# A change to a kernel

A Trainium2 kernel in Tile for eight cores. Each change is traced through the code before it is run; then its result is given, and at the end why.

## The inputs

From the reference program:

~~~python
D_MODEL = 1024
BATCH = 1
SEQ = 256
DEPTH = 2
HEAD_DIM = 64
N_HEADS = D_MODEL // HEAD_DIM
H_DSA = N_HEADS // 2
H_FOX = N_HEADS - H_DSA
D_LATENT = D_MODEL // 8
H_IDX = 8
D_IDX = 64
TOPK_MAX = 256
Q_BLOCK = 128
D_FF = ((8 * D_MODEL // 3 + 127) // 128) * 128
N_BUCKETS = 32
MAX_DISTANCE = 128
EPS = 1e-6
NEG = -1e30
kernel_name = 'hybrid_dsa_fox_macaron'
_drawn_inputs = setup_float32
def setup_float32(seed: int = 0) -> dict:
    key = jax.random.key(0)
    ks = jax.random.split(key, 20)
    in_width = H_DSA * HEAD_DIM + D_LATENT + H_IDX * D_IDX + D_IDX + H_IDX + 3 * H_FOX * HEAD_DIM + H_FOX
    f32 = jnp.float32
    def nrm(k, shape, fan_in):
        return jax.random.normal(k, shape, f32) * (fan_in ** -0.5)
    def gain(k, shape):
        return 1.0 + 0.05 * jax.random.normal(k, shape, f32)
    return {
        'x': jax.random.normal(ks[0], (BATCH, SEQ, D_MODEL), f32),
        'ffn1_norm': gain(ks[1], (DEPTH, D_MODEL)),
        'ffn1_gate': nrm(ks[2], (DEPTH, D_MODEL, D_FF), D_MODEL),
        'ffn1_up': nrm(ks[3], (DEPTH, D_MODEL, D_FF), D_MODEL),
        'ffn1_down': nrm(ks[4], (DEPTH, D_FF, D_MODEL), D_FF),
        'mix_norm': gain(ks[5], (DEPTH, D_MODEL)),
        'w_in': nrm(ks[6], (DEPTH, D_MODEL, in_width), D_MODEL),
        'b_forget': 2.0 + 3.0 * jax.random.uniform(ks[7], (DEPTH, H_FOX), f32),
        'ckv_norm': gain(ks[8], (DEPTH, D_LATENT)),
        'w_uk': nrm(ks[9], (DEPTH, D_LATENT, H_DSA, HEAD_DIM), D_LATENT),
        'w_uv': nrm(ks[10], (DEPTH, D_LATENT, H_DSA, HEAD_DIM), D_LATENT),
        'w_out': nrm(ks[11], (DEPTH, D_MODEL, D_MODEL), D_MODEL),
        'ffn2_norm': gain(ks[12], (DEPTH, D_MODEL)),
        'ffn2_gate': nrm(ks[13], (DEPTH, D_MODEL, D_FF), D_MODEL),
        'ffn2_up': nrm(ks[14], (DEPTH, D_MODEL, D_FF), D_MODEL),
        'ffn2_down': nrm(ks[15], (DEPTH, D_FF, D_MODEL), D_FF),
        'rel_bias': 0.5 * jax.random.normal(ks[16], (N_BUCKETS, H_DSA), f32),
        'final_norm': gain(ks[17], (D_MODEL,)),
    }
def setup_float32(seed=0):
    import zlib
    import numpy as np
    out = dict(_drawn_inputs(seed))
    spreads = {}
    factors = {}
    for name, (base, spread) in spreads.items():
        noise = np.random.default_rng([zlib.crc32(name.encode()), seed]).standard_normal(out[name].shape)
        drawn = base * np.exp(spread * noise) if base else spread * noise
        out[name] = __import__('jax').numpy.asarray(drawn.astype(out[name].dtype))
    for name, factor in factors.items():
        out[name] = (out[name] * factor).astype(out[name].dtype)
    return out
def setup_inputs():
    return {k: jnp.asarray(v).astype(jnp.bfloat16) for k, v in setup_float32(0).items()}
~~~

## The kernel

This version passes the check below. Parts that the changes do not touch are left out, as marked.

~~~python
import math
import ml_dtypes
import numpy as np
import concourse.bass as bass
from concourse import mybir
dt = mybir.dt
ALU = mybir.AluOpType
ACT = mybir.ActivationFunctionType
AX = mybir.AxisListType
BF, F32 = dt.bfloat16, dt.float32
NCORE = 8
D = 1024
S = 256
L = 2
FF = 2816
FC = FF // NCORE
KC = D // 128
EPS = 1e-6
NEG = -1e30
TAKEN = -3e38
TOPK = 64
GROUPS = [list(range(NCORE))]
# ... lines 23 to 37 left out
def _tables():
    bf = ml_dtypes.bfloat16
# ... lines 40 to 43 left out
    c128[:, 256:384] = np.where(s <= q, 0.0, NEG)
# ... lines 45 to 54 left out
    onehot[32, ~past] = NEG
    t = 128 + 16 * np.arange(8)[:, None, None] + np.arange(16)[None, :, None]
    masks = np.where(np.arange(256)[None, None, :] <= t, 0.0, NEG).astype(np.float32)
    return c128.astype(bf), f32, onehot.astype(bf), masks
def kernel(tc, ins, outs):
    nc = tc.nc
    x, out = ins["x"], outs[0]
    pe, ve, ac, po, sy = nc.tensor, nc.vector, nc.scalar, nc.gpsimd, nc.sync
# ... lines 63 to 67 left out
    pid = sy.partition_id()
    with (
        tc.sbuf_pool(name="const", bufs=1) as cp,
        tc.sbuf_pool(name="weights", bufs=1) as wp,
        tc.sbuf_pool(name="recv", bufs=1) as rp,
        tc.sbuf_pool(name="work", bufs=2) as kp,
        tc.psum_pool(name="psum", bufs=1) as pp,
    ):
        def ctile(shape, dtype, name, pool=cp):
            return pool.tile(shape, dtype, name=name, tag=name)
        def wk(shape, dtype, name, bufs=2):
            return kp.tile(shape, dtype, name=name, tag=name, bufs=bufs)
        BUFS = {"gu": 3, "dn": 2, "m": 3}
        def bank(tag, shape, dtype=F32):
            return pp.tile(shape, dtype, name=tag, tag=tag, bufs=BUFS[tag])
        xo = ctile([16, 2, D], BF, "xo")
        sy.dma_start(out=xo[:], in_=x[0].rearrange("(two p) d -> p two d", two=2)[bass.ds(pid * 16, 16)])
        c128 = ctile([128, 512], BF, "c128")
        sy.dma_start(out=c128[:], in_=c128_d[:, :])
        ident, ones, maskf, selT = c128[:, 0:128], c128[:, 128:256], c128[:, 256:384], c128[0:16, 384:512]
        graw = ctile([56, 128], BF, "graw")
        for i, n in enumerate(("ffn1_norm", "mix_norm", "ffn2_norm")):
            ac.dma_start(out=graw[i * 16 : i * 16 + 16, :], in_=ins[n].rearrange("l (c p) -> (l c) p", p=128))
        ac.dma_start(out=graw[48:56, :], in_=ins["final_norm"].rearrange("(c p) -> c p", p=128))
        gains = ctile([128, 7, KC], F32, "gains")
        f32c = ctile([128, 144], F32, "f32c")
        ac.dma_start(out=f32c[:], in_=f32_d[:, :])
        sel, headsel = f32c[:, 0:16], f32c[0:8, 16:144]
        relw = ctile([33, 31 * 8], BF, "relw")
        po.memset(relw[:], 0.0)
        po.memset(relw[32:33, 120:128], 1.0)
        ac.dma_start(out=relw[0:32, 120:128], in_=ins["rel_bias"][:, :])
# ... lines 100 to 102 left out
        epsd, epsc = ctile([128, 1], F32, "epsd"), ctile([128, 1], F32, "epsc")
        po.memset(epsd[:], D * EPS)
        po.memset(epsc[:], 128 * EPS)
        ac.preload_act_table_set("natural_log_exp_and_others")
# ... lines 107 to 109 left out
        def load(ns, out_, in_):
            with nc.allow_non_contiguous_dma(reason="columns of a weight"):
                chunks.append((ns, sy.dma_start(out=out_, in_=in_)))
        def load_ffn(l, which):
            G = ctile([128, KC * FC + 32], BF, f"G{l}{which}", wp)
            U = ctile([128, KC * FC + 32], BF, f"U{l}{which}", wp)
            Dn = ctile([128, 3, D], BF, f"D{l}{which}", wp)
            po.memset(G[:, KC * FC:], 0.0)
            po.memset(U[:, KC * FC:], 0.0)
            for k in range(0, KC, 4):
                for t, n in ((G, "gate"), (U, "up")):
                    load(
                        1077,
                        t[:, k * FC : (k + 4) * FC].rearrange("p (c f) -> p c f", c=4),
                        ins[f"ffn{which}_{n}"][l].rearrange("(c p) f -> p c f", p=128)[:, k : k + 4, :],
                    )
            dsrc = ins[f"ffn{which}_down"][l]
            load(795, Dn[:, 0, :], dsrc[0:128])
            load(795, Dn[:, 1, :], dsrc[128:256])
            load(596, Dn[0:96, 2, :], dsrc[256:352])
            return G, U, Dn
        def load_mix(l):
            W = {}
            w = ins["w_in"][l].rearrange("(c p) f -> p c f", p=128)
            for n, width in (("qi", 512), ("kw", 72), ("a", 128), ("c", 128), ("g", 192)):
                W[n] = ctile([128, KC, width], BF, f"W{n}{l}", wp)
            po.memset(W["c"][:, :, 0:64], 0.0)
            for k in range(0, KC, 4):
                load(1589, W["qi"][:, k : k + 4, :], w[:, k : k + 4, 640:1152])
            load(820, W["kw"][:], w[:, :, 1152:1224])
            load(728, W["a"][:, :, 0:64], w[:, :, bass.ds(pid * 64, 64)])
            load(728, W["a"][:, :, 64:128], w[:, :, bass.ds(1224 + pid * 64, 64)])
            load(448, W["c"][:, :, 0:1], w[:, :, bass.ds(2760 + pid, 1)])
            load(728, W["c"][:, :, 64:128], w[:, :, bass.ds(1736 + pid * 64, 64)])
            load(1456, W["g"][:, :, 0:128], w[:, :, 512:640])
            load(728, W["g"][:, :, 128:192], w[:, :, bass.ds(2248 + pid * 64, 64)])
            ukr = ctile([128, 128], BF, f"ukr{l}", wp)
            po.memset(ukr[:, 64:128], 0.0)
            load(91, ukr[:, 0:64], ins["w_uk"][l].rearrange("c h d -> c (h d)")[:, bass.ds(pid * 64, 64)])
            bfg = ctile([1, 1], BF, f"bf{l}", wp)
            load(10, bfg[:], ins["b_forget"][l : l + 1, bass.ds(pid, 1)])
            gc = ctile([128, 128], BF, f"gc{l}", wp)
            load(182, gc[:], ins["ckv_norm"][l : l + 1, :].to_broadcast([128, 128]))
            W["uv"] = ctile([128, 512], BF, f"uv{l}", wp)
            load(364, W["uv"][:], ins["w_uv"][l].rearrange("c h d -> c (h d)"))
            W["wo"] = wo = ctile([128, 8, D], BF, f"wo{l}", wp)
            for i in range(2):
                for k in range(0, 8, 4):
                    load(
                        1589,
                        wo[64 * i : 64 * i + 64, k : k + 4],
                        ins["w_out"][l][512 * i + 64 * k : 512 * i + 64 * k + 256].rearrange("(h d) f -> d h f", h=4),
                    )
            def finish():
                pt = bank("m", [128, 128], BF)
                pe.transpose(pt[:], ukr[:], ident)
                W["uk"] = ctile([128, 128], BF, f"uk{l}", wp)
                ve.tensor_copy(W["uk"][0:64, :], pt[0:64, :])
                W["bf"] = ctile([1, 1], F32, f"bff{l}", wp)
                ve.tensor_copy(W["bf"][:], bfg[:])
                W["gc"] = ctile([128, 128], F32, f"gcf{l}", wp)
                ve.tensor_scalar(W["gc"][:], gc[:], math.sqrt(128.0), None, ALU.mult)
            W["finish"] = finish
            return W
        weights = {(0, 1): load_ffn(0, 1)}
        win = ctile([33, 272], BF, "win")
        sy.dma_start(out=win[:], in_=one_d[:, bass.ds(112 - pid * 16, 272)])
        masks = ctile([16, 256], F32, "masks")
        sy.dma_start(out=masks[:], in_=mask_d[bass.ds(pid, 1), :, :].squeeze(0))
        weights[0, "mix"] = load_mix(0)
        upfront = len(chunks)
        weights[0, 2] = load_ffn(0, 2)
        weights[1, 1] = load_ffn(1, 1)
        weights[1, "mix"] = load_mix(1)
        weights[1, 2] = load_ffn(1, 2)
        queue = chunks[upfront:]
        def feed(inst, ns):
            while queue and ns > 0:
                t, d = queue.pop(0)
                ns -= t
                tc.add_manual_dep(
                    d.ins, inst.ins.name, mybir.DependencyInfo(mybir.DependencyClass.Sync, mybir.DependencyReason.DATA),
                    reason="paced load",
                )
        pg_ = bank("m", [128, 56], BF)
        pe.transpose(pg_[:], graw[:], ident[0:56, 0:56])
        ve.tensor_scalar(gains[:].rearrange("p n c -> p (n c)"), pg_[:], 32.0, None, ALU.mult)
        shared = []
        def rbuf(shape, name):
            t = ctile(shape, BF, name, rp)
# ... lines 200 to 209 stand in the diff
                inc = cc.remote_dma_broadcast_einops(dst, src, remote_sem=sem, repeat="R p f -> S p R f")
                cc.wait_inc(sem, inc, acquire=[dst])
            def scatter(dst, src):
# ... lines 213 to 221 stand in the diff
                for c in range(KC):
                    pe.matmul(st[:], ones, sq[:, c, :], start=(c == 0), stop=(c == KC - 1))
                lg = wk([128, 16], F32, "lg")
                ac.activation(lg[:], st[:], ACT.Ln, bias=epsd[:])
                rstd = wk([128, 16], F32, "rstd")
# ... lines 227 to 300 stand in the diff
                ve.tensor_scalar(pn[:, 0:n], p[:, 0:n], rs[:], None, ALU.mult)
                pt = bank("m", [128, 256], BF)
# ... lines 303 to 311 stand in the diff
                tv = lambda a: a.rearrange("p (s t) -> p s t", s=8)
                pq4 = bank("m", [128, 16, 4])
                for j in range(4):
                    for c in range(KC):
                        pe.matmul(pq4[:, :, j], W["qi"][:, c, 128 * j : 128 * j + 128], hn[:, c, :], start=(j == 0 and c == 0), stop=(c == KC - 1), skip_group_check=True)
                pw8 = bank("m", [8, 16])
                for c in range(KC):
                    pe.matmul(pw8[:], W["kw"][:, c, 64:72], hn[:, c, :], start=(c == 0), stop=(c == KC - 1))
                qi = wk([128, 64], BF, "qi")
                ac.copy(qi[:], pq4[:].rearrange("p t j -> p (t j)"))
                z = wk([8, 128], F32, "z")
                ve.tensor_tensor(
                    z[:].rearrange("p (a t j) -> p a t j", a=2, t=16), headsel.rearrange("p (a t j) -> p a t j", a=2, t=16),
                    pw8[:].unsqueeze(1).unsqueeze(3).to_broadcast([8, 2, 16, 4]), ALU.mult,
                )
                pw = bank("m", [128, 1])
# ... lines 328 to 333 stand in the diff
                    if c == 0:
# ... lines 335 to 406 stand in the diff
                FS = wk([128, 8, 16], BF, "FS")
# ... lines 408 to 420 stand in the diff
                ol = wk([128, 128], BF, "ol")
                ve.tensor_copy(ol[:], pol[:])
                po_ = bank("m", [64, 8, 16])
                olv = ol[:].rearrange("c (t h) -> c h t", h=8)
# ... lines 425 to 430 stand in the diff
                        pe.matmul(
                            pw_[:, c, :], W["wo"][:, hh, c * 128 : c * 128 + 128], O[:, hh, :],
                            start=(hh == 0 and c == 0), stop=(hh == 7), skip_group_check=True,
# ... lines 434 to 479 stand in the diff
~~~

## The check

Each version is built for the chip and then run in the instruction-level simulator with its race detector on. The run must end, and the outputs must be finite and agree with the reference within bounds. A version can fail by a data race, a semaphore race, a deadlock, NaN or inf, wrong values, a read of memory that it has not written, or a refusal by the build. The simulator fills memory that was never written with NaN and refuses most reads of bytes that still belong to an earlier tile. Tile gives a tile its slot at its first write; tiles of one tag take their slots in the order in which the code first writes them, while other ready work may be reordered; a deadlock over slots is found when the kernel is built.

## Change 1, to the kernel above

~~~diff
--- before.py
+++ after.py
@@ -200,10 +200,10 @@
             shared.append(t[:])
             return t
         AG = [rbuf([128, 8, 128], f"ag{X}") for X in range(2)]
-        RS = [rbuf([128, 8, 128], f"rs{X}") for X in range(2)]
+        RS = [[rbuf([128, 8, 64], f"rs{X}{b}") for b in range(2)] for X in range(2)]
         QL = [[rbuf([128, 8, 16], f"ql{l}{X}") for X in range(2)] for l in range(L)]
         OB = [[rbuf([128, 8, 16], f"or{l}{X}") for X in range(2)] for l in range(L)]
-        with tc.collective(replica_groups=GROUPS, shared_outs=shared, sems=2 * (1 + 7 * L)) as cc:
+        with tc.collective(replica_groups=GROUPS, shared_outs=shared, sems=2 * (1 + 9 * L)) as cc:
             free = list(cc.sems)
             def gather(dst, src):
                 sem = free.pop()
@@ -213,9 +213,10 @@
                 sem = free.pop()
                 inc = cc.remote_dma_broadcast_einops(dst, src, remote_sem=sem, rearrange="R p S f -> S p R f")
                 cc.wait_inc(sem, inc, acquire=[dst])
-            def norm(h, gain):
-                sq = wk([128, KC, 16], BF, "sq")
-                ac.activation(sq[:], h[:], ACT.Square)
+            def norm_gather(h, gain, X, squares=None):
+                sq = squares or wk([128, KC, 16], BF, "sq")
+                done = 4 if squares else 0
+                ac.activation(sq[:, done:], h[:, done:], ACT.Square)
                 hg = wk([128, KC, 16], F32, "hg")
                 ve.tensor_tensor(hg[:], h[:], gains[:, gain].unsqueeze(2).to_broadcast([128, KC, 16]), ALU.mult)
                 st = bank("m", [128, 16])
@@ -227,74 +228,94 @@
                 ac.activation(rstd[:], lg[:], ACT.Exp, scale=-0.5)
                 hn = wk([128, KC, 16], BF, "hn", 4)
                 ve.tensor_tensor(hn[:], hg[:], rstd[:].unsqueeze(1).to_broadcast([128, KC, 16]), ALU.mult)
-                return hn
-            def norm_gather(h, gain, X):
-                hn = norm(h, gain)
                 gather(AG[X][:], hn[:].rearrange("p c t -> p (c t)"))
                 return hn
             def view(X):
                 return AG[X][:].rearrange("p r (c t) -> p r c t", c=KC)
-            def ffn(h, X, W, budget, by_row=False):
+            def ffn(h, X, W, budget, gain, by_row=False):
                 G, U, Dn = W
                 hv = view(X)
-                rs = RS[X]
                 act = wk([128, 3, 128], BF, "act")
                 gu = [bank("gu", [128, 2, 128]) for _ in range(3)]
-                def project(j, c):
+                def project(j, i, c):
+                    w = (G, U)[i]
                     o = c * FC + j * 128
-                    m = pe.matmul(gu[j][:, 0, :], G[:, o : o + 128], hv[:, :, c, :], start=(c == 0), stop=(c == KC - 1), skip_group_check=True)
-                    pe.matmul(gu[j][:, 1, :], U[:, o : o + 128], hv[:, :, c, :], start=False, stop=(c == KC - 1), skip_group_check=True)
-                    return m
-                if by_row:
-                    for c in range(KC):
-                        for j in range(3):
-                            first = project(j, c)
-                for j in range(3):
-                    if not by_row:
-                        for c in range(KC):
-                            m = project(j, c)
-                            if j == 0 and c == 0:
-                                feed(m, budget)
+                    return pe.matmul(
+                        gu[j][:, i, :], w[:, o : o + 128], hv[:, :, c, :],
+                        start=(i == 0 and c == 0), stop=(c == KC - 1), skip_group_check=True,
+                    )
+                def sigmoid(j):
                     n = 128 if j < 2 else 96
-                    e = wk([128, 128], F32, "e", 3)
+                    e = wk([128, 128], F32, "e", 4)
                     ac.activation(e[0:n], gu[j][0:n, 0, :], ACT.Exp, scale=-1.0)
                     ac.activation(e[0:n], e[0:n], ACT.Ln, bias=1.0)
                     ac.activation(e[0:n], e[0:n], ACT.Exp, scale=-1.0)
-                    s = wk([128, 128], F32, "sg", 3)
-                    ve.tensor_copy(s[0:n], gu[j][0:n, 1, :])
-                    ve.tensor_tensor(s[0:n], s[0:n], gu[j][0:n, 0, :], ALU.mult)
+                    return e
+                def silu_up(j, e):
+                    n = 128 if j < 2 else 96
+                    s = wk([128, 128], F32, "sg", 4)
+                    ve.tensor_tensor(s[0:n], gu[j][0:n, 0, :], gu[j][0:n, 1, :], ALU.mult)
                     ve.tensor_tensor(act[0:n, j, :], s[0:n], e[0:n], ALU.mult)
-                pd = [bank("dn", [128, 4, 128]), bank("dn", [128, 4, 128])]
-                dn = wk([128, 8, KC, 16], BF, "dn")
-                for ks in ((0, 1), (2,)):
-                    for b in range(2):
-                        for k in ks:
-                            n = 128 if k < 2 else 96
-                            for i in range(4):
-                                c = b * 4 + i
-                                pe.matmul(
-                                    pd[b][:, i, :], Dn[0:n, k, c * 128 : c * 128 + 128], act[0:n, k, :],
-                                    start=(k == 0 and i == 0), stop=(k == 2), skip_group_check=True,
-                                )
-                for b, eng in ((0, ve.tensor_copy), (1, ac.copy)):
-                    eng(dn[:].rearrange("p s c t -> p c s t")[:, b * 4 : b * 4 + 4], pd[b][:].rearrange("p c (s t) -> p c s t", s=8))
-                scatter(rs[:], dn[:].rearrange("p s c t -> p s (c t)"))
-                ps = bank("m", [128, 128])
-                for r in range(8):
-                    m = pe.matmul(ps[:], ident, rs[:, r, :], start=(r == 0), stop=(r == 7))
-                    if r == 0:
-                        feed(m, budget)
+                e = {}
+                steps = [(0, 0), (0, 1), (1, 0), (2, 0), (1, 1), (2, 1)]
+                if by_row:
+                    for c in range(KC):
+                        for j, i in steps:
+                            project(j, i, c)
+                for k, (j, i) in enumerate(steps):
+                    if k in (2, 4):
+                        yield
+                    if not by_row:
+                        for c in range(KC):
+                            m = project(j, i, c)
+                        if k == 0:
+                            feed(m, budget)
+                    if i == 0:
+                        e[j] = sigmoid(j)
+                    else:
+                        silu_up(j, e[j])
+                yield
+                for b in range(2):
+                    pd = bank("dn", [128, 4, 128])
+                    for k in range(3):
+                        n = 128 if k < 2 else 96
+                        for i in range(4):
+                            c = b * 4 + i
+                            pe.matmul(
+                                pd[:, i, :], Dn[0:n, k, c * 128 : c * 128 + 128], act[0:n, k, :],
+                                start=(k == 0 and i == 0), stop=(k == 2), skip_group_check=True,
+                            )
+                    dn = wk([128, 8, 4, 16], BF, "dn", 3)
+                    for i, eng in ((0, ac.copy), (2, ve.tensor_copy)):
+                        eng(dn[:].rearrange("p s c t -> p c s t")[:, i : i + 2], pd[:, i : i + 2, :].rearrange("p c (s t) -> p c s t", s=8))
+                    scatter(RS[X][b][:], dn[:].rearrange("p s c t -> p s (c t)"))
+                yield
                 hn = wk([128, KC, 16], F32, "h", 4)
-                ve.scalar_tensor_tensor(
-                    hn[:].rearrange("p c t -> p (c t)"), ps[:], 0.5, h[:].rearrange("p c t -> p (c t)"), ALU.mult, ALU.add
-                )
-                return hn
-            def softmax_t(pl, n, name):
+                sq = wk([128, KC, 16], BF, "sq")
+                for b in range(2):
+                    ps = bank("m", [128, 64])
+                    for r in range(8):
+                        m = pe.matmul(ps[:], ident, RS[X][b][:, r, :], start=(r == 0), stop=(r == 7))
+                        if r == 0 and b == 1:
+                            feed(m, budget)
+                    part = slice(4 * b, 4 * b + 4)
+                    ve.scalar_tensor_tensor(
+                        hn[:, part].rearrange("p c t -> p (c t)"), ps[:], 0.5, h[:, part].rearrange("p c t -> p (c t)"), ALU.mult, ALU.add
+                    )
+                    if b == 0:
+                        ac.activation(sq[:, 0:4], hn[:, 0:4], ACT.Square)
+                        yield
+                hb = norm_gather(hn, gain, X, sq)
+                yield
+                return hn, hb
+            def softmax_t(pl, n, name, copy, pauses):
                 nm = wk([128, 1], F32, name + "nm")
                 ve.tensor_reduce(nm[:], pl[:, 0:n], AX.X, ALU.max, negate=True)
                 p = wk([128, 256], BF, name + "p")
                 sm = wk([128, 1], F32, name + "sm")
                 ac.activation(p[:, 0:n], pl[:, 0:n], ACT.Exp, bias=nm[:], accum_out=sm[:])
+                if pauses:
+                    yield
                 rs = wk([128, 1], F32, name + "rs")
                 ve.reciprocal(rs[:], sm[:])
                 pn = wk([128, 256], BF, name + "pn")
@@ -303,9 +324,9 @@
                 for k in range(n // 128):
                     pe.transpose(pt[:, k * 128 : k * 128 + 128], pn[:, k * 128 : k * 128 + 128], ident)
                 ps = wk([128, 256], BF, name + "pt")
-                ve.tensor_copy(ps[:, 0:n], pt[:, 0:n])
+                copy(ps[:, 0:n], pt[:, 0:n])
                 return ps
-            def mix(h, hn, W, kv, X, l):
+            def mix(h, hn, W, kv, X, l, gain):
                 n = 128 * (X + 1)
                 cols = slice(X * 128, X * 128 + 128)
                 hv = view(X)
@@ -328,6 +349,7 @@
                 pe.matmul(pw[:], z[:], one8[:], start=True, stop=True)
                 wcol = wk([128, 1], F32, "wcol")
                 ac.copy(wcol[:], pw[:])
+                yield
                 pk = bank("m", [72, 128])
                 for c in range(KC):
                     m = pe.matmul(pk[:], W["kw"][:, c, :], hv[:, :, c, :], start=(c == 0), stop=(c == KC - 1))
@@ -335,72 +357,82 @@
                         feed(m, 2200)
                 ve.tensor_copy(kv["ki"][0:64, cols], pk[0:64, :])
                 ac.copy(kv["ki"][64:128, cols], pk[0:64, :])
+                pa = bank("gu", [128, 128])
+                for c in range(KC):
+                    pe.matmul(pa[:], W["a"][:, c, :], hv[:, :, c, :], start=(c == 0), stop=(c == KC - 1))
                 prel = bank("m", [128, 256])
                 for a in range(2):
                     hp = slice(64 * a, 64 * a + 64)
                     pe.matmul(prel[hp, 0:n], qi[hp, :], kv["ki"][hp, 0:n], start=True, stop=True)
                 rw = wk([128, 256], F32, "rw")
                 ve.tensor_scalar(rw[:, 0:n], prel[:, 0:n], 0.0, wcol[:], ALU.max, ALU.mult)
+                hc = wk([128, KC, 128], BF, "hc")
+                ve.tensor_copy(hc[:].rearrange("p c (r t) -> p c r t", r=8), hv.rearrange("p r c t -> p c r t"))
+                qa = wk([128, 128], BF, "qa")
+                ac.mul(qa[:], pa[:], 0.125)
+                pc = bank("gu", [128, 128])
+                for c in range(KC):
+                    pe.matmul(pc[:], W["c"][:, c, :], hv[:, :, c, :], start=(c == 0), stop=(c == KC - 1))
                 psc = bank("m", [16, 256])
                 pe.matmul(psc[:, 0:n], sel, rw[:, 0:n], start=True, stop=True)
                 work = wk([16, 256], F32, "work")
                 ve.tensor_tensor(work[:, 0:n], psc[:, 0:n], masks[:, 256 - n : 256], ALU.add)
-                pa = bank("gu", [128, 128])
-                for c in range(KC):
-                    pe.matmul(pa[:], W["a"][:, c, :], hv[:, :, c, :], start=(c == 0), stop=(c == KC - 1))
-                pc = bank("gu", [128, 128])
-                for c in range(KC):
-                    pe.matmul(pc[:], W["c"][:, c, :], hv[:, :, c, :], start=(c == 0), stop=(c == KC - 1))
-                qa = wk([128, 128], BF, "qa")
-                ac.mul(qa[:], pa[:], 0.125)
                 pl = bank("gu", [128, 128])
                 pe.matmul(pl[:], W["uk"][0:64, :], qa[0:64, :], start=True, stop=True)
                 QS = wk([128, 8, 16], BF, "QS")
                 ac.copy(QS[:], tv(pl[:]))
                 scatter(QL[l][X][:], QS[:])
+                m8 = wk([16, 8], F32, "m8")
+                def top8(rounds):
+                    for r in range(rounds):
+                        ve.max(m8[:], work[:, 0:n])
+                        m = ve.match_replace(work[:, 0:n], m8[:], work[:, 0:n], TAKEN)
+                    feed(m, 1000)
+                yield
                 ac.copy(kv["fk"][64:128, cols], pc[64:128, :])
-                fm = wk([1, 128], F32, "fm")
-                ve.tensor_scalar(fm[:], pc[0:1, :], W["bf"][:], 0.0, ALU.add, ALU.min)
                 fa = wk([1, 128], F32, "fa")
                 ac.activation(fa[:], pc[0:1, :], ACT.Abs, bias=W["bf"][:])
                 fe = wk([1, 128], F32, "fe")
                 ac.activation(fe[:], fa[:], ACT.Exp, scale=-1.0)
                 fl = wk([1, 128], F32, "fl")
                 ac.activation(fl[:], fe[:], ACT.Ln, bias=1.0)
+                fm = wk([1, 128], F32, "fm")
+                ve.tensor_scalar(fm[:], pc[0:1, :], W["bf"][:], 0.0, ALU.add, ALU.min)
+                top8(1)
+                pgc = bank("dn", [128, 192])
+                for c in range(KC):
+                    pe.matmul(pgc[:], hc[:, c, :], W["g"][:, c, :], start=(c == 0), stop=(c == KC - 1))
+                junk = wk([128, 128], BF, "junk")
+                ss = wk([128, 1], F32, "ss")
+                ac.activation(junk[:], pgc[:, 0:128], ACT.Square, accum_out=ss[:])
+                rc, lc = wk([128, 1], F32, "rc"), wk([128, 1], F32, "lc")
+                ac.activation(lc[:], ss[:], ACT.Ln, bias=epsc[:])
+                ac.activation(rc[:], lc[:], ACT.Exp, scale=-0.5)
+                ac.copy(kv["v"][:, X, :], pgc[:, 128:192])
                 lf = wk([1, 128], F32, "lf")
                 ve.tensor_tensor(lf[:], fm[:], fl[:], ALU.subtract)
                 init = 0.0 if X == 0 else kv["cum"][0:1, 127:128]
                 ve.tensor_tensor_scan(kv["cum"][0:1, cols], posone[:], lf[:], init, ALU.mult, ALU.add)
-                hc = wk([128, KC, 128], BF, "hc")
-                ve.tensor_copy(hc[:].rearrange("p c (r t) -> p c r t", r=8), hv.rearrange("p r c t -> p c r t"))
-                pgc = bank("dn", [128, 192])
-                for c in range(KC):
-                    pe.matmul(pgc[:], hc[:, c, :], W["g"][:, c, :], start=(c == 0), stop=(c == KC - 1))
-                junk = wk([128, 128], BF, "junk")
-                ss = wk([128, 1], F32, "ss")
-                ac.activation(junk[:], pgc[:, 0:128], ACT.Square, accum_out=ss[:])
-                rc = wk([128, 1], F32, "rc")
-                lc = wk([128, 1], F32, "lc")
-                ac.activation(lc[:], ss[:], ACT.Ln, bias=epsc[:])
-                ac.activation(rc[:], lc[:], ACT.Exp, scale=-0.5)
+                top8(1)
                 ve.scalar_tensor_tensor(kv["c"][:, X, :], pgc[:, 0:128], rc[:], W["gc"][:], ALU.mult, ALU.mult)
-                ac.copy(kv["v"][:, X, :], pgc[:, 128:192])
                 pct = bank("m", [128, 128], BF)
                 pe.transpose(pct[:], kv["c"][:, X, :], ident)
                 ac.copy(kv["ct"][:, cols], pct[:])
-                m8 = wk([16, 8], F32, "m8")
-                for r in range(TOPK // 8):
-                    ve.max(m8[:], work[:, 0:n])
-                    m = ve.match_replace(work[:, 0:n], m8[:], work[:, 0:n], TAKEN)
-                    if r % 2 == 1:
-                        feed(m, 1000)
-                mb = wk([16, 256], BF, "mb")
-                ve.tensor_scalar(mb[:, 0:n], work[:, 0:n], -2e38, NEG, ALU.is_gt, ALU.mult)
-                pf = bank("dn", [128, 256])
+                yield
+                pf = bank("gu", [128, 256])
                 pe.matmul(pf[:, 0:n], qa[64:128, :], kv["fk"][64:128, 0:n], start=True, stop=False)
                 pe.matmul(pf[:, 0:n], negone[:], kv["cum"][0:1, 0:n], start=False, stop=False)
                 pe.matmul(pf[:, n - 128 : n], ident, maskf, start=False, stop=True)
-                pt = softmax_t(pf, n, "f")
+                top8(1)
+                g = softmax_t(pf, n, "f", ac.copy, True)
+                next(g)
+                top8(1)
+                yield
+                try:
+                    next(g)
+                except StopIteration as e:
+                    pt = e.value
+                top8(1)
                 pvf = bank("m", [128, 128])
                 for k in range(X + 1):
                     pe.matmul(pvf[64:128, :], kv["v"][:, k, :], pt[:, k * 128 : k * 128 + 128], start=(k == 0), stop=(k == X))
@@ -408,13 +440,22 @@
                 ac.copy(FS[64:128], tv(pvf[64:128, :]))
                 O = OB[l][X]
                 scatter(O[64:128], FS[64:128])
+                top8(1)
+                yield
+                top8(1)
+                yield
+                top8(1)
+                mb = wk([16, 256], BF, "mb")
+                ve.tensor_scalar(mb[:, 0:n], work[:, 0:n], -2e38, NEG, ALU.is_gt, ALU.mult)
+                yield
                 qv = wk([128, 128], BF, "qv")
                 ac.copy(qv[:].rearrange("p (t r) -> p r t", r=8), QL[l][X][:])
-                pq = bank("dn", [128, 256])
+                pq = bank("m", [128, 256])
                 pe.matmul(pq[:, 0:n], qv[:], kv["ct"][:, 0:n], start=True, stop=False)
                 pe.matmul(pq[:, 0:n], ident, bias[:, 256 - n : 256], start=False, stop=False)
                 pe.matmul(pq[:, 0:n], selT, mb[:, 0:n], start=False, stop=True)
-                pt = softmax_t(pq, n, "d")
+                pt = yield from softmax_t(pq, n, "d", ve.tensor_copy, True)
+                yield
                 pol = bank("m", [128, 128])
                 for k in range(X + 1):
                     pe.matmul(pol[:], kv["c"][:, k, :], pt[:, k * 128 : k * 128 + 128], start=(k == 0), stop=(k == X))
@@ -425,6 +466,7 @@
                 for hh in range(8):
                     pe.matmul(po_[:, hh, :], W["uv"][:, hh * 64 : hh * 64 + 64], olv[:, hh, :], start=True, stop=True)
                 ve.tensor_copy(O[0:64], po_[:])
+                yield
                 pw_ = bank("m", [128, KC, 16])
                 for hh in range(8):
                     for c in range(KC):
@@ -434,46 +476,66 @@
                         )
                 out_ = wk([128, KC, 16], F32, "h", 4)
                 ve.tensor_tensor(out_[:], pw_[:], h[:], ALU.add)
-                return out_
-            hs, hns = [], [None, None]
-            for X in range(2):
+                yield
+                hb = norm_gather(out_, gain, X)
+                yield
+                return out_, hb
+            def chain(X):
                 pt = bank("m", [128, KC, 16], BF)
                 for c in range(KC):
                     pe.transpose(pt[:, c, :], xo[:, X, c * 128 : c * 128 + 128], ident[0:16, 0:16])
                 h = wk([128, KC, 16], F32, "h", 4)
                 ve.tensor_copy(h[:], pt[:])
-                hs.append(h)
                 norm_gather(h, 0, X)
-            pb = bank("m", [128, 256])
-            for q in range(16):
-                pe.matmul(pb[:], relw[:, (15 - q) * 8 : (15 - q) * 8 + 128], win[:, 15 - q : 271 - q], start=(q == 0), stop=(q == 15))
+                yield
+                for l in range(L):
+                    h, hb = yield from ffn(h, X, weights[l, 1], 1500 if l else 0, 2 + l, by_row=(l == 0 and X == 0))
+                    W = weights[l, "mix"]
+                    if X == 0:
+                        W["finish"]()
+                        kvs[l] = {
+                            "ki": wk([128, 256], BF, "ki", 1), "fk": wk([128, 256], BF, "fk", 1), "ct": wk([128, 256], BF, "ct", 1),
+                            "c": wk([128, 2, 128], BF, "ckv", 1), "v": wk([128, 2, 64], BF, "v", 1), "cum": wk([1, 256], F32, "cum", 1),
+                        }
+                    h, hb = yield from mix(h, hb, W, kvs[l], X, l, 4 + l)
+                    h, hb = yield from ffn(h, X, weights[l, 2], 1500, 1 if l < L - 1 else 6)
+                fc = wk([128, KC, 128], BF, "hc")
+                ve.tensor_copy(fc[:].rearrange("p c (r t) -> p c r t", r=8), view(X).rearrange("p r c t -> p c r t"))
+                py = bank("dn", [128, D], BF)
+                for c in range(KC):
+                    pe.transpose(py[:, c * 128 : c * 128 + 128], fc[:, c, :], ident)
+                yt = wk([128, D], BF, "yt", 1)
+                ve.tensor_copy(yt[:], py[:])
+                sy.dma_start(out=out[0, X * 128 : X * 128 + 128, :], in_=yt[:])
+            def position_bias():
+                pb = bank("m", [128, 256])
+                for q in range(16):
+                    pe.matmul(pb[:], relw[:, (15 - q) * 8 : (15 - q) * 8 + 128], win[:, 15 - q : 271 - q], start=(q == 0), stop=(q == 15))
+                ve.tensor_copy(bias[:], pb[:])
             bias = ctile([128, 256], BF, "bias")
-            ve.tensor_copy(bias[:], pb[:])
-            for l in range(L):
-                last = l == L - 1
-                for X in range(2):
-                    hs[X] = ffn(hs[X], X, weights[l, 1], 1500 if l else 0, by_row=(l == 0 and X == 0))
-                    hns[X] = norm_gather(hs[X], 2 + l, X)
-                W = weights[l, "mix"]
-                W["finish"]()
-                kv = {
-                    "ki": wk([128, 256], BF, "ki", 1), "fk": wk([128, 256], BF, "fk", 1), "ct": wk([128, 256], BF, "ct", 1),
-                    "c": wk([128, 2, 128], BF, "ckv", 1), "v": wk([128, 2, 64], BF, "v", 1), "cum": wk([1, 256], F32, "cum", 1),
-                }
-                for X in range(2):
-                    hs[X] = mix(hs[X], hns[X], W, kv, X, l)
-                    norm_gather(hs[X], 4 + l, X)
-                for X in range(2):
-                    hs[X] = ffn(hs[X], X, weights[l, 2], 1500)
-                    if not last:
-                        norm_gather(hs[X], 1, X)
-                        continue
-                    norm_gather(hs[X], 6, X)
-                    fc = wk([128, KC, 128], BF, "hc")
-                    ve.tensor_copy(fc[:].rearrange("p c (r t) -> p c r t", r=8), view(X).rearrange("p r c t -> p c r t"))
-                    py = bank("dn", [128, D], BF)
-                    for c in range(KC):
-                        pe.transpose(py[:, c * 128 : c * 128 + 128], fc[:, c, :], ident)
-                    yt = wk([128, D], BF, "yt")
-                    ve.tensor_copy(yt[:], py[:])
-                    sy.dma_start(out=out[0, X * 128 : X * 128 + 128, :], in_=yt[:])
+            kvs = {}
+            f_at = (0, 1.0, 1.9, 3.2, 6.0, 6.6)
+            m_at = (
+                (-1.4, 0, 2.3, 4.2, 5.0, 6.2, 6.9, 7.6, 8.6, 9.5, 10.9, 13.0),
+                (-1.4, 0, 2.3, 4.6, 5.6, 7.3, 8.4, 9.5, 10.6, 11.5, 13.0, 15.1),
+            )
+            stage = ((9.3, 16.0), (9.3, 18.5))
+            plan = []
+            for X in range(2):
+                t = 5.0 + 4.4 * X
+                plan.append((0.1 * X, X))
+                for l in range(L):
+                    plan += [(t + a, X) for a in f_at]
+                    t += stage[X][0]
+                    plan += [(t + a, X) for a in m_at[X]]
+                    t += stage[X][1]
+                    plan += [(t + a, X) for a in f_at]
+                    t += stage[X][0]
+                plan.append((t, X))
+            plan.sort()
+            halves = [chain(0), chain(1)]
+            with tc.manual_schedule():
+                for i, (_, X) in enumerate(plan):
+                    next(halves[X], None)
+                    if i == 1:
+                        position_bias()
~~~

### Trace

1. The diff in order.
 - `RS` becomes two [128, 8, 64] buffers per half. `sems` goes from 2*(1+7L) to 2*(1+9L).
 - `norm` merges into `norm_gather`, with optional `squares`.
 - `ffn` becomes a generator. It has a new projection order, tags "e" and "sg" go to 4 slots, the VectorE step is rewritten in `silu_up`, and "dn" is cut in two with 3 slots.
 - The reduction is split in two parts, with "sq" shared into the norm.
 - `softmax_t` and `mix` become generators. `top8` is spread out, `pf` moves to "gu", `pq` moves to "m", and "yt" gets 1 slot.
 - `chain`, `position_bias`, `plan` and `tc.manual_schedule()` replace the main loop.

2. Semaphores. Each half pops one for its first gather. Each ffn pops two scatters and one gather, and each mix pops two scatters and one gather. Per layer that is 3+3+3 = 9, so 2*(1+18) = 38, which equals the new count. Every `free.pop()` gives a fresh semaphore, so no two transfers share one.

3. Does `plan` match the yields? The ffn yields at k=2, k=4, after the loop, after the scatters, after b==0 and after the gather: six, matching `f_at`. The mix yields twelve times, counting the d-softmax pause and leaving out the f-softmax `next(g)`; `m_at` has twelve entries. Each half needs 1+48+1 = 50 resumes, and the plan has 50. `top8` is called eight times with one round each, so 64 entries are taken, equal to TOPK.

4. Can a remote write reach `RS[X][b]` or `AG[X]` while it is read? The next scatter into RS follows a gather whose data needs both `ps` sums on every core. The next gather into AG after an ffn needs both scatters, hence `act`, hence all projections. In the mix it needs `O`, hence `pf` and `v`, hence `pa`, `pc`, `hc`; `pk` precedes `pa` on TensorE, where the Trainium skill's TensorE page says matmuls complete in program order. Each reuse has a data chain behind it.

5. Slots under a fixed order. For half 0, the first ffn runs from 5.0, mix from 12.9 and ffn2 from 30.3; layer 1 starts at 39.6, its mix at 47.5, and its ffn2 at 64.9. For half 1 the times are 9.4, 17.3, 37.2, 46.5, 54.4 and 74.3.
 - "gu" has three slots. The three ffn tiles live over offsets 0 to 1.9: 5.0–6.9 and 9.4–11.3, then 30.3–32.2, 37.2–39.1 and 39.6–41.5. The tight place is 46.5–48.4 for half 1, where half 0's 47.5 segment uses only "m" and its `pa` comes at 48.9.
 - `pc` lives from the second mix segment to the third (14.3–16.6, 18.7–21.0), with no ffn projection between.
 - All "m" and "dn" PSUM tiles are consumed within the segment that writes them.

6. SBUF tags. "h" holds at most an old and a new tile per half, 4 of 4. "e" holds `e[1]` and `e[2]` together in one half, 2 of 4. "sq" holds one per half. "work", "m8", "qa", "hc" and "mb" hold one per half, 2 slots. The `kvs` tiles have one slot: layer 1 first writes `ki` at 48.9, and half 1 last reads layer 0 near 30.2. No cycle appears.

7. Are paced loads placed before their readers? Half 0's layer-0 `pk` feed pops three 1077 chunks. Its first three `top8` calls pop the rest of (0,2), and the eighth finishes (1,1). Half 1's feeds take the rest of the layer-1 mix weights before 47.5, and the ffn budgets take (1,2). None waits on its own reader.

8. Accumulation in `project`. `start=(i == 0 and c == 0)` clears the bank's bits once. The up columns 128–255 then meet clear bits at c=0 and are overwritten, in both loop orders. `sigmoid(0)` reads the bank while (0,1) is to write it; Tile orders same-bank pairs of engines. The same ordering covers ScalarE and VectorE both reading `pd`.

9. `silu_up` operands. The old lines were `ve.tensor_copy(s[0:n], gu[j][0:n, 1, :])` and then a product of `s` with `gu[j][0:n, 0, :]`: one PSUM tensor per instruction. The new line is `ve.tensor_tensor(s[0:n], gu[j][0:n, 0, :], gu[j][0:n, 1, :], ALU.mult)`. `gu` comes from `bank`, so it is in `pp`, PSUM, and both inputs are slices of it. Is this legal? The Trainium skill's PSUM page says a VectorE instruction takes at most one tensor input from PSUM; given two, the second reads as zeros and no error is reported. The exceptions there (pointer scalars, match pairs) do not cover it: these are two [n, 128] tensor streams.

10. Following the values: for j = 0, 1 and 2 alike, `gu[j][:, 1, :]` reads as zero, so `s` = gate * 0 = 0 and `act` = 0 * e = 0. `pd` is then zero, both scatters send zeros, and `ps` is zero. `hn` = 0.5*0 + h = h. All four ffn calls add nothing, in both halves. Everything stays finite, and the final norm still normalises, but the output lacks every FFN term.

11. Remaining places. `bias` is written by `position_bias` after the second plan entry, well before `pq`. `sq[:, 0:4]` is written before the norm reads all of `sq`. `FS` and `O` keep their halves. "e" and "sg" grow by 1 KiB together, while "dn" and "yt" shrink by more, so space does not tighten.

12. Weighing. Semaphores, slots, paced loads and remote reuse all close. The two-PSUM product is met on every schedule in the first ffn. By the rule stated it gives silent zeros, hence finite wrong values. A builder check on operands could turn this into a refusal, but no printed line shows one. The forecast is wrong values.

Verdict before the run: it gives wrong values (chance of passing: 20 in 100).

### Result

The version was refused by the build.

~~~text
AssertionError: tensor_tensor: in0 and in1 cannot both be in PSUM; an instruction reads at most one non-scalar input from PSUM (copy one to SBUF first)
~~~

## Trying a fix

Step 9 found the fault: in `silu_up`, `in0` is `gu[j][0:n, 0, :]` and `in1` is `gu[j][0:n, 1, :]`, both PSUM. A repair can pair each slice with an SBUF operand; multiplying the gate by `e` first does so without adding an instruction. No other printed VectorE line has two PSUM tensor inputs.

~~~diff
--- before.py
+++ after.py
@@ -255,6 +255,6 @@
                     n = 128 if j < 2 else 96
                     s = wk([128, 128], F32, "sg", 4)
-                    ve.tensor_tensor(s[0:n], gu[j][0:n, 0, :], gu[j][0:n, 1, :], ALU.mult)
-                    ve.tensor_tensor(act[0:n, j, :], s[0:n], e[0:n], ALU.mult)
+                    ve.tensor_tensor(s[0:n], gu[j][0:n, 0, :], e[0:n], ALU.mult)
+                    ve.tensor_tensor(act[0:n, j, :], s[0:n], gu[j][0:n, 1, :], ALU.mult)
                 e = {}
                 steps = [(0, 0), (0, 1), (1, 0), (2, 0), (1, 1), (2, 1)]
~~~

Each product now has one PSUM and one SBUF input. `s` holds gate times sigmoid in float32, and `act` is the same three-factor product with different rounding. Tiles, slots and yields stay as they were, and `gu` is still consumed in the same segment. The refusal came early in the build, so a later fault, in the manual order, the paced loads or the reuse of `squares`, may have been hidden; the printed plan and slot counts close, so passing is likelier. Chance of passing: 77 in 100.

The patched version passed the check.

The run confirms that the patch cures the fault: both products now have one PSUM input each, and the race detector, values and slots also held; the patched version was not run on a chip. The rest of the change stays. The first product, which used to need only `gu`, now also waits for `e`. The forecast's "came early in the build" is likely, but rests on no printed line.

## Why change 1 failed

The rule that decides the case is the limit of one non-scalar PSUM input per instruction. It stands in the message, and the Trainium skill's PSUM page states it for VectorE. Before the change, `ve.tensor_copy` moved the up half into the SBUF tile `s`, so the product that followed had a single PSUM input. The change removed that copy.

On a chip. The build refuses this version, so no program exists and nothing reaches a chip.

The trace in hindsight. Step 9 reached the right line and the right rule, and quoted both versions. Steps 10 and 12 then went wrong on when the rule is met. Step 10 carried the page's "reads as zeros" through to missing FFN terms, and step 12 ranked that first because "no printed line shows" a builder check. That assumed that a rule which the chip does not report is also not tested at build. The operands are static: each tile's pool is known at the call, and a refusal comes before any simulated value.

Step 7's "the eighth finishes (1,1)" is false, because it counts half 0's feeds alone. Half 1's `pk` feed at 18.7 falls between half 0's fourth and fifth `top8` calls (segments at 18.5 and 19.3), so the fifth finishes (1,1). Half 1's eighth `top8` also takes the first chunk of (1,2), so the ffn budgets take only its rest. Every paced load still precedes its reader. Step 2's 38 and step 3's counts of 50 recount correctly, and the patched version, which keeps them, passed.

To carry over. When a change drops a PSUM-to-SBUF copy or fuses two VectorE operations, check the pool of both tensor inputs; two non-scalar PSUM inputs in one instruction (match pairs apart) are illegal, and this builder refuses them, so the forecast is a build refusal before wrong values.
